# A change to a kernel

A Trainium2 kernel in raw Bass. Each change is traced through the code before it is run; then its result is given, and at the end why.

## The inputs

From the reference program:

~~~python
D_MODEL = 1024
BATCH = 1
SEQ = 256
DEPTH = 2
N_EVEN = (DEPTH + 1) // 2
N_ODD = DEPTH // 2
EPS = 1e-6
ROPE_THETA = 10000.0
Q_BLOCK = 128
GDN_HEADS = 4
GDN_DK = 128
GDN_DV = 128
GDN_CONV = 4
GDN_CHUNK = 64
GDN_QK = GDN_HEADS * GDN_DK
GDN_V = GDN_HEADS * GDN_DV
GDN_CONV_CH = 2 * GDN_QK + GDN_V
MOBA_HEADS = 4
MOBA_DH = 128
MOBA_BLOCK = 256
MOBA_TOPK = 3
MOBA_W = MOBA_HEADS * MOBA_DH
HY_SIZES = (GDN_CONV_CH, GDN_V, GDN_HEADS, GDN_HEADS, MOBA_W, MOBA_W, MOBA_W)
HY_IN = sum(HY_SIZES)
HY_SPLITS = tuple(int(i) for i in np.cumsum(HY_SIZES)[:-1])
HY_OUT = GDN_V + MOBA_W
MLA_HEADS = 8
MLA_Q_RANK = 512
MLA_KV_RANK = 256
MLA_NOPE = 128
MLA_ROPE = 64
MLA_V = 128
MLA_IN = MLA_Q_RANK + MLA_KV_RANK + MLA_ROPE
PEER_HEADS = 8
PEER_NKEYS = 128
PEER_EXPERTS = PEER_NKEYS * PEER_NKEYS
PEER_DKEY = 256
PEER_TOPK = 16
PEER_TOK_CHUNK = 128
GRID_W = 64
HEAD_DIM = 64
ATT_Q_HEADS = 8
ATT_KV_HEADS = 2
ATT_Q_W = ATT_Q_HEADS * HEAD_DIM
HY_WIDTH = 512
HY_ORDER = 2
def setup_inputs(seed=0):
    out = dict(first_inputs(seed))
    for name, value in second_inputs(seed + 1).items():
        if name != "x":
            out[name + "_2"] = value
    return out
def setup_inputs(seed=0):
    import zlib
    import numpy as np
    out = dict(_drawn_inputs(seed))
    spreads = {}
    factors = {'norm_mix': 4.912,
     'norm_ffn': 3.372,
     'gdn_o_norm': 6.533,
     'mla_q_norm': 8.0,
     'mla_kv_norm': 8.0,
     'ln_mix_2': 3.016,
     'attn_qnorm_2': 8.0,
     'attn_knorm_2': 8.0,
     'hy_b1_2': 5.589,
     'hy_b2_2': 4.136,
     'hy_b3_2': 3.303,
     'hy_freq_2': 8.0,
     'gla_b_lr_2': 2.879,
     'gla_onorm_2': 6.891,
     'ln_x_2': 8.0,
     'ln_mem_2': 8.0,
     'x_qnorm_2': 8.0,
     'x_knorm_2': 8.0,
     'ln_mlp_2': 3.728}
    for name, (base, spread) in spreads.items():
        noise = np.random.default_rng([zlib.crc32(name.encode()), seed]).standard_normal(out[name].shape)
        drawn = base * np.exp(spread * noise) if base else spread * noise
        out[name] = jnp.asarray(drawn.astype(out[name].dtype))
    for name, factor in factors.items():
        out[name] = (out[name] * factor).astype(out[name].dtype)
    return out
~~~

## The kernel

This version passes the check below. Parts that the changes do not touch are left out, as marked.

~~~python
from contextlib import ExitStack
import concourse.bass as bass
from concourse import mybir
import numpy as np
F32 = mybir.dt.float32
F32R = mybir.dt.float32r
I32 = mybir.dt.int32
U32 = mybir.dt.uint32
ALU = mybir.AluOpType
ACT = mybir.ActivationFunctionType
AX = mybir.AxisListType.X
P = 128
# ... lines 13 to 17 left out
DEPTH = 2
# ... lines 19 to 101 left out
    def nth(self, eng, name, n=1):
        k = (str(eng.engine), name)
        self.seen[k] = self.seen.get(k, 0) + n
        return self.seen[k]
def two_blocks(nc, a, upto=99):
    ctx = ExitStack()
    with ctx:
        S = Signals(nc, ctx)
# ... lines 110 to 116 left out
        with nc.sbuf_tensor("big", [P, NKEY * T], F32) as big:
# ... lines 118 to 166 left out
        TE, VE, SE, GE, SP = nc.tensor, nc.vector, nc.scalar, nc.gpsimd, nc.sync
# ... lines 168 to 189 left out
        before = {}
# ... lines 191 to 393 left out
        def split_low():
# ... lines 395 to 398 left out
            VE.tensor_tensor(piece(p, ring_r), w, high_part(p, w).bitcast(F32), ALU.subtract)\
# ... lines 400 to 405 left out
        def split_x_dve(src, x_low, x_high):
            for c in range(0, src.shape[1], 2):
                VE.wait_ge(S["x_high"], S.nth(VE, "x_high"))
                VE.tensor_tensor(x_low[:, c:c + 2, :], src[:, c:c + 2, :], x_high[:, c:c + 2, :].bitcast(F32),
                                 ALU.subtract).then_inc(S["x_split"], 1)
# ... lines 411 to 513 left out
        def shifted_norm_dve(rs, scale, shift, x_low, x_high):
            norm_dve()
            for c in range(DC + 2):
# ... lines 517 to 519 left out
                if c >= 2:
# ... lines 521 to 524 left out
                    VE.scalar_tensor_tensor(out=x_low[:, u, :], in0=h[:, u, :], scalar=shift[:, u:u + 1],
                        in1=x_high[:, u, :].bitcast(F32), op0=ALU.add, op1=ALU.subtract).then_inc(S[signal], 1)
                    if u % 2 == 0:
                        VE.wait_ge(S[signal], S.nth(VE, signal))
        def norm_split_dve(rs, scale, x_low, x_high):
            norm_dve()
            for c in range(0, DC + 2, 2):
# ... lines 532 to 535 left out
                if c >= 2:
# ... lines 537 to 539 left out
                    VE.tensor_tensor(x_low[:, u, :], h[:, u, :], x_high[:, u, :].bitcast(F32), ALU.subtract)\
# ... lines 541 to 660 left out
            VE.tensor_reduce(st[:, o:o + 2], t, AX, ALU.max).then_inc(S["dve_step"], 1)
# ... lines 662 to 768 left out
        def plan_peer(L):
            if L == DEPTH - 1:
# ... lines 771 to 774 left out
        def plan_second(L):
# ... lines 776 to 800 left out
            if L < DEPTH - 1:
# ... lines 802 to 805 left out
            if L < DEPTH - 1:
# ... lines 807 to 932 left out
        def reduced_dve(dst, ang, shift, turns, name):
            VE.tensor_scalar(turns, ang, 1 / TWO_PI, shift / TWO_PI, ALU.mult, ALU.add).then_inc(S["dve_step"], 1)
            VE.wait_ge(S["dve_step"], S.nth(VE, "dve_step"))
            VE.tensor_scalar(turns, turns, MAGIC, MAGIC, ALU.add, ALU.subtract).then_inc(S["dve_step"], 1)
# ... lines 937 to 947 left out
                VE.tensor_scalar(dst, dst, shift, None, ALU.add).then_inc(S["dve_step"], 1)
# ... lines 949 to 952 left out
            VE.tensor_copy(posf, pos_in).then_inc(S["dve_step"], 1)
# ... lines 954 to 981 left out
                VE.tensor_tensor(q[:, c0:c0 + n, :], q[:, c0:c0 + n, :], bc(cosv), ALU.mult).then_inc(S["dve_step"],
                    1)
# ... lines 984 to 990 left out
        def hybrid_places():
# ... lines 992 to 1022 left out
            z.t1, z.t2 = uvr[:, 5120:5376], uvr[:, 5376:5632]
# ... lines 1024 to 1325 left out
        def hybrid_dve():
# ... lines 1327 to 1354 left out
            VE.tensor_copy(z.bb[:, :, 0:4], z.ba[:, :, 0:4]).then_inc(S["dve_step"], 1)
# ... lines 1356 to 1364 left out
            VE.tensor_scalar(z.beta, z.bb[:, :, 0:4], 1.0, None, ALU.add).then_inc(S["dve_step"], 1)
# ... lines 1366 to 1368 left out
            VE.tensor_scalar(z.nbeta, z.beta, -1.0, None, ALU.mult).then_inc(S["dve_step"], 1)
# ... lines 1370 to 1374 left out
            VE.tensor_scalar(z.g, z.g, -1.0, None, ALU.mult).then_inc(S["dve_step"], 1)
# ... lines 1376 to 1393 left out
            VE.tensor_tensor(split8(z.decT), t, lastdim(gcv[:, :, 0:4], GC), ALU.subtract).then_inc(S["gate_sums"], 1)
# ... lines 1395 to 1409 left out
            VE.tensor_tensor(z.dec, z.dec, lastdim(by8(z.nbeta), GC), ALU.mult).then_inc(S["dve_step"], 1)
# ... lines 1411 to 1441 left out
            for r in range(ROUNDS):
# ... lines 1443 to 1448 left out
                if r == 1:
                    rope_angles_dve(0, z.cos, z.sin, z.pos, z.t1, z.t2)
# ... lines 1451 to 1458 left out
            def new_values(c):
# ... lines 1460 to 1462 left out
                VE.tensor_tensor(z.vnew[rows], z.u[rows, 4 * m_:4 * m_ + 4, :], t[rows],
                    ALU.subtract).then_inc(S["v_new"], 1)
# ... lines 1465 to 1513 left out
        def latent_angles_dve(step):
# ... lines 1515 to 1522 left out
            if step == 0:
                VE.tensor_copy(n, pos_in).then_inc(S["dve_step"], 1)
# ... lines 1525 to 1528 left out
                scalars(n, n, MAGIC, MAGIC, ALU.add, ALU.subtract)
# ... lines 1530 to 1532 left out
            elif step == 2:
                scalars(n, r, 1 / TWO_PI, 0.25, ALU.mult, ALU.add)
                scalars(n, n, MAGIC, MAGIC, ALU.add, ALU.subtract)
# ... lines 1536 to 1788 left out
        LOW_PHASE = ((0,) * EXPERTS,) * DEPTH
        HIGH_PHASE = ((0, 0, 0),) * DEPTH
# ... lines 1791 to 1794 left out
        experts_high = [high_places(L) for L in range(DEPTH)]
# ... lines 1796 to 1826 left out
        def peer_pe(L):
# ... lines 1828 to 1897 left out
            for m_ in range(NKEY):
                outputs(m_)
                if L == DEPTH - 1 and m_ in NET_PE:
# ... lines 1901 to 1923 left out
        def peer_act(L):
# ... lines 1925 to 1979 left out
            for m_ in range(HIGHS, NKEY):
# ... lines 1981 to 1986 left out
                if L == DEPTH - 1 and m_ in NET_ACT:
# ... lines 1988 to 2006 left out
        def peer_dve(L):
# ... lines 2008 to 2021 left out
            for t in range(TM):
# ... lines 2023 to 2025 left out
                VE.tensor_copy(z.i, z.iu).then_inc(S["dve_step"], 1)
# ... lines 2027 to 2032 left out
                VE.tensor_scalar(z.pv, z.pu, 4, None, ALU.logical_shift_right).then_inc(S["dve_step"], 1)
                VE.wait_ge(S["dve_step"], S.nth(VE, "dve_step"))
                VE.tensor_scalar(z.pu, z.pu, 15, None, ALU.bitwise_and).then_inc(S["dve_step"], 1)
                VE.wait_ge(S["dve_step"], S.nth(VE, "dve_step"))
                VE.tensor_copy(z.pa, z.pv).then_inc(S["dve_step"], 1)
                VE.wait_ge(S["dve_step"], S.nth(VE, "dve_step"))
                VE.tensor_copy(z.pb, z.pu).then_inc(S["dve_step"], 1)
# ... lines 2040 to 2047 left out
                    VE.tensor_reduce(dst, z.eq, AX, ALU.add).then_inc(S["dve_step"], 1)
                    VE.wait_ge(S["dve_step"], S.nth(VE, "dve_step"))
                signal = "top_shifted" if t == TM - 1 else "dve_step"
                VE.tensor_tensor(gate, z.top, z.top[:, :, 0:1].to_broadcast([P, PEER_H, 16]),
                    ALU.subtract).then_inc(S[signal], 1)
# ... lines 2053 to 2057 left out
                VE.tensor_reduce(z.sum, z.gates[t], AX, ALU.add).then_inc(S["dve_step"], 1)
# ... lines 2059 to 2101 left out
            def v_low(m_):
                e = NKEY + m_
                VE.wait_ge(S["expert_high"], NE * L + e + 1)
                VE.tensor_tensor(expert_low(L, e), expert(L, e), expert_high(L, e).bitcast(F32), ALU.subtract)\
                    .then_inc(S["v_split"], 1)
                VE.wait_ge(S["product_high"], NKEY * L + m_ + 1)
                VE.tensor_tensor(prod_low[m_ % PRODUCTS], chunks[:, m_, :], prod_high[m_ % PRODUCTS].bitcast(F32),
                                 ALU.subtract).then_inc(S["product_split"], 1)
# ... lines 2110 to 2113 left out
            for m_ in range(HIGHS, NKEY):
# ... lines 2115 to 2117 left out
                if L == DEPTH - 1 and m_ in NET_DVE:
# ... lines 2119 to 2151 left out
        def peer_sp(L):
# ... lines 2153 to 2161 left out
            for e in range(NE):
# ... lines 2163 to 2177 left out
                if L == DEPTH - 1 and m_ + MOD_LAG == NET_LOAD:
# ... lines 2179 to 2183 left out
        def peer_pool(L):
            for j in range(NKEY):
                GE.wait_ge(S["expert_high"], NE * L + j + 1)
                GE.tensor_tensor(expert_low(L, j), expert(L, j), expert_high(L, j).bitcast(F32), ALU.subtract)\
# ... lines 2188 to 2201 left out
        def load_weight(i):
            kc, n = weights[i][2:4]
            if i - RING >= 0 and i - RING in weight_done:
                SP.wait_ge(S[weight_done[i - RING][0]], weight_done[i - RING][1])
            if weights[i][5] is None:
                dst = ring_slot(i)[:, 0:kc * n].rearrange("p (c n) -> p c n", c=kc)
                SP.dma_start(dst, weights[i][1]).then_inc(S[f"weights_in_{i % RING}"], 16)
            else:
                for r0, nr, c0, nc_, part in weights[i][5]:
                    dst = ring_slot(i)[r0:r0 + nr, c0:c0 + nc_]
                    if len(part.shape) == 3:
                        dst = dst.rearrange("p (c n) -> p c n", c=part.shape[1])
                    SP.dma_start(dst, part).then_inc(S[f"weights_in_{i % RING}"], 16)
        def tables_sp():
            SP.wait_ge(S["experts_used"], NKEY * DEPTH)
            SP.dma_start(hyc, a["hyena_tables"]).then_inc(S["tables_in"], 16)
        def ones_sp():
            SP.dma_start(consts[:, 0:2 * P], a["consts"][:, 0:2 * P]).then_inc(S["ones_in"], 16)
        def x_sp():
            SP.dma_start(x, a["xT"].rearrange("(c p) n -> p c n", p=P)).then_inc(S["x_in"], 16)
        def inputs_sp():
            for dst, src in ((consts[:, 2 * P:], a["consts"][:, 2 * P:]),
                             (pos_in, a["positions"].partition_broadcast(P)),
                             (zh.al[:, 0:4], a["gdn_a_log"].partition_broadcast(P)),
                             (zh.al[:, 4:8], a["gdn_dt_bias"].partition_broadcast(P))):
                SP.dma_start(dst, src).then_inc(S["inputs_in"], 16)
        def windows_sp():
            SP.wait_ge(S["mix_split"], 4)
            SP.dma_start(hyc[:, 2048:4096], a["hyena_tables"][:, 2048:4096]).then_inc(S["tables_in"], 16)
        hyc = uvr[:, 0:4096]
        h_fwd = hyc[:, 0:1024].rearrange("p (m n) -> p m n", m=TM)
        h_inv = hyc[:, 1024:2048].rearrange("p (k t) -> p k t", k=4)
        h_win = hyc[:, 2048:3072].rearrange("p (m n) -> p m n", m=TM)
        h_winb = hyc[:, 3072:4096].rearrange("p (m n) -> p m n", m=TM)
        def second_places():
            z, r = Z(), Scratch(True)
            r.more = 6152
            z.sq, z.rs6 = r.mat(8), r.mat(6)
            z.rs = z.rs6[:, 0:4, :]
            after_norm = (r.at, r.more)
            z.ya, z.yb, z.yc = r.mat(4), r.mat(4), r.mat(4)
            after_y = (r.at, r.more)
            z.F = r.get(4096).rearrange("p (o w k n) -> p o w k n", o=2, w=2, k=2)
            z.sinv = r.get(8)
            after_f = (r.at, r.more)
            back = lambda to: rewind(r, to)
            z.h1, z.h2, z.ang, z.turns, z.net = (uvr[:, 6152 + T * k:6152 + T * (k + 1)] for k in range(5))
            z.P, z.Q, z.A = (r.get(2048).rearrange("p (m o n) -> p m o n", m=TM, o=2) for _ in range(3))
            halves = lambda v: [v[:, 0:512], v[:, 512:1024]]
            row = lambda m: big[:, SCR + after_norm[0] + 1024 * m:SCR + after_norm[0] + 1024 * m + 1024]
            z.fb, z.mags = [halves(row(0)), halves(row(1))], [halves(row(2)), halves(r.get(1024))]
            at = lambda lo, n: big[:, SCR + lo:SCR + lo + n]
            parts = lambda v: v.rearrange("p (c n) -> p c n", n=T)
            tokens = lambda v: v.rearrange("p (m n) -> p m n", m=TM)
            base = after_f[0]
            z.q, z.k = parts(at(base, 1024)), parts(at(base + 1024, 512))
            z.v = tokens(at(base + 1536, 256))
            z.p = [parts(at(base + 1792 + 512 * i, 512)) for i in range(2)]
            z.pt = [parts(at(base + 2816 + 512 * i, 512)) for i in range(2)]
            z.st, z.tmp = at(base + 3840, 8), parts(at(base + 3848, 512))
            pad_at = base + 4360
            z.pad = at(pad_at, 12 * 258).rearrange("p (c n) -> p c n", n=258)
            u_at = pad_at + 12 * 258
            z.u0, z.u12 = parts(at(u_at, 1024)), parts(uvr[:, 6152:8200])
            z.u = [z.u0[:, c, :] for c in range(4)] + [z.u12[:, c, :] for c in range(8)]
            z.go = parts(at(u_at + 1024, 1024))
            assert u_at + 2048 <= SCR_N
            z.gq, z.gv = parts(at(0, 1024)), tokens(at(1024, 1024))
            rs_at = DC * T
            z.lr = at(rs_at, T)
            z.aT = [at(rs_at + T, 1024).rearrange("p (g n) -> p g n", g=8)]
            z.e = z.aT[0].rearrange("p (m g) n -> p m (g n)", m=TM)
            z.t2 = z.rs6[:, 4:6, :]
            z.ut = tokens(at(base, 1024))
# ... lines 2276 to 2281 stand in the diff
            z.ei = [parts(at(base + 1024 + 512 * d, 512)) for d in range(2)]
            z.kt = tokens(at(base + 2048, 512))
            z.dec = at(base + 2560, 16).rearrange("p (d g c) -> p d g c", d=2, g=2)
            z.kd = [tokens(at(base + 4096 + 512 * d, 512)) for d in range(2)]
            z.S = [at(base + 5120 + 1024 * d, 1024).rearrange("p (g c n) -> p g c n", g=2, c=NCH) for d in range(2)]
            f_at = after_y[0]
            z.gates = [parts(hyc[:, 2048:4096]), parts(at(f_at, 2048)), parts(at(f_at + 2048, 2048))]
            z.mix = z.gates[0]
            z.y = (z.ya, z.yb, z.yc)
            split_at_ = lambda lo, n: rest_r[:, lo:lo + n].rearrange("p (c n) -> p c n", n=T)
            z.y_high = [split_at_(base + 1024 * k, 1024) for k in range(3)]
            z.y_low = [split_at_(after_norm[0] + 1024 * k, 1024) for k in range(3)]
            z.mix_high, z.mix_low = split_at_(base + 3072, 2048), split_at_(base + 5120, 2048)
            z.mn, z.mn_low = parts(uvr[:, 6152:8200]), parts(uvr_r[:, 6152:8200])
            z.mn_high, z.mem_rs = split_at_(SCR_N - 2168, 2048), z.rs6[:, 5:6, :]
            assert base + 7168 <= SCR_N - 2168
            back(after_norm)
            z.xk, z.xq = r.mat(8), r.mat(8)
            z.xv = r.get(2048).rearrange("p (m n) -> p m n", m=TM)
            z.xp = [r.mat(2) for _ in range(2)]
            z.xpt = [r.mat(2) for _ in range(2)]
            z.xst = r.get(8)
            back(after_norm)
            z.act_high, z.act_low = parts(r.split(D_FF // P * T)), parts(r.split(D_FF // P * T))
            z.h_high = parts(uvr_r[:, 4104:4104 + DC * T])
            z.relu = [parts(uvr[:, 6152 + i * 512:6152 + (i + 1) * 512]) for i in range(2)]
            z.act = [parts(uvr[:, 7176 + i * 512:7176 + (i + 1) * 512]) for i in range(2)]
            first_at = r.at - 2 * (D_FF // P) * T
            z.act_pairs = rest_r[:, first_at:r.at].rearrange("p (w c n) -> p c w n", w=2, n=T)
            return z
        def rewind(r, to):
            r.at, r.more = to
        z2 = second_places()
        def open_dve():
            VE.tensor_copy(small[:, 1:2], small[:, 0:1]).then_inc(S["places_free"], 1)
            VE.wait_ge(S["places_free"], S.nth(VE, "places_free"))
        net_tiles = {}
        def net_weights(L):
            i = net_slot[L]
            return ring_slot(i)[:, 0:FT + P]
        def net_pe(L, k):
            z = z2
            if k == 0:
                i = net_slot[L]
                TE.wait_ge(S[f"weights_in_{i % RING}"], weights_in(i))
            else:
                TE.wait_ge(S["net_ready"], 2 * L + 1)
            if L == 0 and k == 0:
                TE.wait_ge(S["tables_back"], 32)
            w = net_weights(L)
            b = acquire("act")
            lhs, rhs = ((w[0:33, FT:FT + 64], C["zpos"][0:33, :]),
                        (w[0:64, FT + 64:FT + 128], z.h1[0:64, :]))[k]
            mm(ps[0:64, b, 0:T], lhs, rhs, start=True, stop=True).then_inc(S["tile_for_act"], 1)
            frees(b, "net_out")
            net_tiles[L, k] = b, acquired["act"]
        def net_act(L, k):
            z = z2
            taken["act"] += 1
            SE.wait_ge(S["net_angles"], S.nth(SE, "net_angles"))
            SE.activation((z.h1, z.h2)[k][0:64, :], z.ang[0:64, :], ACT.Sin).then_inc(S["net_ready"], 1)
            SE.wait_ge(S["net_ready"], S.nth(SE, "net_ready"))
        def net_dve(L, k):
            z = z2
            if k == 0:
                VE.memset(z.h2[64:65, :], 1.0).then_inc(S["dve_step"], 1)
                VE.wait_ge(S["dve_step"], S.nth(VE, "dve_step"))
            else:
                VE.wait_ge(S["net_ready"], 2 * L + 1)
            b, n = net_tiles[L, k]
            VE.wait_ge(S["tile_for_act"], n)
            VE.tensor_scalar(z.net[0:64, :], ps[0:64, b, 0:T], V[("hy_b1", "hy_b2")[k]][0:64, L:L + 1],
                V["hy_freq"][0:64, 2 * L + k:2 * L + k + 1], ALU.add, ALU.mult).then_inc(S["net_out"], 1)
            VE.wait_ge(S["net_out"], S.nth(VE, "net_out"))
            reduced_dve(z.ang[0:64, :], z.net[0:64, :], 0.0, z.turns[0:64, :], "net_angles")
        def filter_pe(L):
            z = z2
# ... lines 2359 to 2390 left out
        def filter_act(L):
            z = z2
# ... lines 2393 to 2401 left out
            spectra = [z.F[:, o, w, k, :] for o in range(2) for w in range(2) for k in range(2)]
# ... lines 2403 to 2413 left out
        def filter_dve(L):
            z = z2
# ... lines 2416 to 2421 left out
            for o in range(2):
                for t in range(TM):
# ... lines 2424 to 2429 left out
                    VE.tensor_tensor(z.Q[:, t, o, :], b, f, ALU.subtract).then_inc(S["filter_ready"], 1)
# ... lines 2431 to 2447 left out
        def mixer_linears(L):
            z = z2
# ... lines 2450 to 2453 left out
            yield from split_steps("hyena_in", x_high, x_low, DC, 1536, "act", "hyena_in")
# ... lines 2455 to 2468 left out
        def mixers_pe(L):
            z = z2
# ... lines 2471 to 2505 left out
            def logits():
                TE.wait_ge(S["lr_in"], expected["lr_in"])
                TE.wait_ge(S[f"weights_in_{net % RING}"], weights_in(net))
                for d in range(2):
# ... lines 2510 to 2514 left out
                    frees(b, "logits")
                last_use(net, ("logits", expected["logits"]))
            for o in range(2):
# ... lines 2518 to 2525 left out
                if o == 0:
                    linear()
                    logits()
                TE.wait_ge(S["probs_turned"], turned)
                for part in range(2):
                    for k in range(2):
# ... lines 2532 to 2536 left out
                        frees(b, "u_spectrum")
                linear()
                pair = [acquire("dve") for _ in range(2)]
                for part in range(2):
                    TE.wait_ge(S["y_spectrum"], S.nth(TE, "y_spectrum"))
                    for b, c0 in zip(pair, (0, 2)):
                        for c in (c0, c0 + 1):
                            for k in range(2):
                                m = mm(ps[:, b, (c - c0) * T:(c - c0 + 1) * T], z.Y[:, part, k, c * P:(c + 1) * P],
# ... lines 2546 to 2626 left out
        def mixers_act(L):
            z = z2
# ... lines 2629 to 2664 left out
            for o in range(2):
# ... lines 2666 to 2674 left out
                evict_act([z.U[:, w, k, :] for w in range(2) for k in range(2)], frees="u_spectrum", n=4)
# ... lines 2676 to 2713 left out
            split_x_act(z.y[2], z.y_high[2])
            gate_in(2, 1)
            split_x_act(z.mn, z.mn_high, "h_part")
            for q in range(2, 4):
                gate_in(2, q)
            logs_and_exps()
            for _ in range(6):
                split_high()
            for j in range(4):
                SE.wait_ge(S["mixed"], S.nth(SE, "mixed"))
                pair = slice(2 * j, 2 * j + 2)
                SE.activation(z.mix_high[:, pair, :], z.mix[:, pair, :], ACT.Copy).then_inc(S["mix_high"], 1)
                SE.wait_ge(S["mix_high"], S.nth(SE, "mix_high"))
        def mixers_dve(L):
            z = z2
            open_dve()
            VE.memset(z.pad[:, :, 0:1], 0.0).then_inc(S["dve_step"], 1)
            VE.wait_ge(S["dve_step"], S.nth(VE, "dve_step"))
            VE.memset(z.pad[:, :, 257:258], 0.0).then_inc(S["dve_step"], 1)
            VE.wait_ge(S["dve_step"], S.nth(VE, "dve_step"))
            for _ in range(5):
                split_low()
            norm_dve()
            VE.scalar_tensor_tensor(out=z.q, in0=z.q, scalar=V["att_qn"][:, L:L + 1], in1=z.rs6[:, 0:4, :],
                op0=ALU.mult, op1=ALU.mult).then_inc(S["dve_step"], 1)
            VE.wait_ge(S["dve_step"], S.nth(VE, "dve_step"))
            VE.scalar_tensor_tensor(out=z.k, in0=z.k, scalar=V["att_kn"][:, L:L + 1], in1=z.rs6[:, 4:6, :],
                op0=ALU.mult, op1=ALU.mult).then_inc(S["gqa_normed"], 1)
            VE.wait_ge(S["gqa_normed"], S.nth(VE, "gqa_normed"))
            split_low()
            if L == 0:
                VE.wait_ge(S["tables_back"], 32)
            rotate_dve(z.q, 4, C["axcos"], C["axsin"], z.tmp, "dve_step")
            rotate_dve(z.k, 2, C["axcos"], C["axsin"], z.tmp, "k_rotated")
            VE.memset(z.lr[0:64, :], 1.0).then_inc(S["lr_ones"], 1)
            VE.wait_ge(S["lr_ones"], S.nth(VE, "lr_ones"))
            split_low()
            def out(i):
                VE.tensor_copy(z.ya[:, i, :], take("dve")[:, 0:T]).then_inc(S["o_out"], 1)
                VE.wait_ge(S["o_out"], S.nth(VE, "o_out"))
            w = V["hy_conv"][:, 36 * L:36 * L + 36].rearrange("p (c j) -> p c j", j=3)
            def conv_tap(j, lo, hi):
                for c in range(lo, hi):
                    src = z.pad[:, c, j:j + T]
                    if j == 0:
                        VE.tensor_scalar(z.u[c], src, w[:, c, 0:1], None, ALU.mult).then_inc(S["dve_step"], 1)
                    else:
                        VE.scalar_tensor_tensor(out=z.u[c], in0=src, scalar=w[:, c, j:j + 1],
                                                in1=z.u[c], op0=ALU.mult, op1=ALU.add).then_inc(S["dve_step"], 1)
                VE.wait_ge(S["dve_step"], S.nth(VE, "dve_step", hi - lo))
            def between(i):
                split_low()
                if i == 3:
                    VE.wait_ge(S["hyena_in"], S.nth(VE, "hyena_in", 2))
                if 3 <= i < 6:
                    conv_tap(i - 3, 0, 4)
                if i == 5:
                    VE.tensor_copy(small[:, 1:2], small[:, 0:1]).then_inc(S["conv_in"], 1)
                    VE.wait_ge(S["conv_in"], S.nth(VE, "conv_in"))
            attention_pairs_dve(HEADS, z.p, 64 ** -0.5, z.st, out, between)
            VE.wait_ge(S["hyena_in"], S.nth(VE, "hyena_in", 4))
            for j in range(3):
                conv_tap(j, 4, 12)
            split_low()
            for d in range(2):
                VE.tensor_copy(z.e[:, :, d * T:(d + 1) * T],
                    take("dve").rearrange("p (m n) -> p m n", m=TM)).then_inc(S["logits"], 1)
                VE.wait_ge(S["logits"], S.nth(VE, "logits"))
            VE.tensor_scalar(z.lg, z.e, 0.0, None, ALU.min).then_inc(S["dve_step"], 1)
            VE.wait_ge(S["dve_step"], S.nth(VE, "dve_step"))
            VE.scalar_tensor_tensor(out=z.e, in0=z.e, scalar=-1.0, in1=z.e, op0=ALU.mult,
                op1=ALU.max).then_inc(S["logit_abs"], 1)
            VE.wait_ge(S["logit_abs"], S.nth(VE, "logit_abs"))
            for o in range(2):
# ... lines 2788 to 2802 stand in the diff
                for c in range(4):
                    v = z.u0[:, c, :]
                    VE.tensor_scalar(v, v, skip[:, c:c + 1], None, ALU.mult).then_inc(S["dve_step"], 1)
                VE.wait_ge(S["dve_step"], S.nth(VE, "dve_step", 4))
                for c0 in (0, 2):
                    t = take("dve")
                    for c in (c0, c0 + 1):
                        v = z.u0[:, c, :]
                        signal = "convolved" if c > c0 else "dve_step"
                        VE.scalar_tensor_tensor(out=v, in0=t[:, (c - c0) * T:(c - c0 + 1) * T],
                            scalar=z.sinv[:,
                            4 * o + c:4 * o + c + 1], in1=v, op0=ALU.mult, op1=ALU.add).then_inc(S[signal], 1)
                        VE.wait_ge(S[signal], S.nth(VE, signal))
                if o == 0:
                    VE.tensor_tensor(z.u0, z.u12[:, 0:4, :], z.u0, ALU.mult).then_inc(S["conv_in"], 1)
                    VE.wait_ge(S["conv_in"], S.nth(VE, "conv_in"))
                    VE.wait_ge(S["logit_ln"], S.nth(VE, "logit_ln"))
                    VE.tensor_tensor(z.lg, z.lg, z.e, ALU.subtract).then_inc(S["dve_step"], 1)
                    VE.wait_ge(S["dve_step"], S.nth(VE, "dve_step"))
                    VE.tensor_scalar(z.lg, z.lg, 1.0 / 16, None, ALU.mult).then_inc(S["g_ready"], 1)
                    VE.wait_ge(S["g_ready"], S.nth(VE, "g_ready"))
                    split_low()
                else:
                    VE.tensor_tensor(z.yb, z.u12[:, 4:8, :], z.u0, ALU.mult).then_inc(S["branches_ready"], 1)
                    VE.wait_ge(S["branches_ready"], S.nth(VE, "branches_ready"))
            for d in range(2):
                VE.wait_ge(S["cum_out"], S.nth(VE, "cum_out"))
                v = z.eb[d].rearrange("p g (c n) -> p g c n", n=GC)
                VE.tensor_copy(z.dec[:, d].unsqueeze(3),
                    v[:, :, :, GC - 1:GC] if d == 0 else v[:, :, :, 0:1]).then_inc(S["dve_step"], 1)
                VE.wait_ge(S["dve_step"], S.nth(VE, "dve_step"))
                VE.scalar_tensor_tensor(out=z.eb[d], in0=z.gq[:, 0:2, :], scalar=64 ** -0.5, in1=z.eb[d],
                    op0=ALU.mult, op1=ALU.mult).then_inc(S["dve_step"], 1)
                VE.wait_ge(S["dve_step"], S.nth(VE, "dve_step"))
                VE.tensor_tensor(z.ei[d], z.ei[d], z.gq[:, 2:4, :], ALU.mult).then_inc(S["dve_step"], 1)
                VE.wait_ge(S["dve_step"], S.nth(VE, "dve_step"))
            VE.wait_ge(S["gla_kt"], S.nth(VE, "gla_kt"))
            for d in range(2):
                VE.wait_ge(S["rem_out"], S.nth(VE, "rem_out"))
                signal = "gla_scaled" if d else "dve_step"
                VE.tensor_tensor(z.kd[d], z.kd[d], z.kt, ALU.mult).then_inc(S[signal], 1)
                VE.wait_ge(S[signal], S.nth(VE, signal))
            for d in range(2):
                for w_ in range(2):
                    dst = z.aT[d].rearrange("p (t g w) n -> p w t g n", t=TM, w=2)[:, w_]
                    VE.tensor_tensor(dst, take("dve").rearrange("p (t g n) -> p t g n", t=TM, g=2),
                        C["upto" if d == 0 else "later"].unsqueeze(1).unsqueeze(1).to_broadcast([P, TM, 2,
                        P]), ALU.mult).then_inc(S["intra"], 1)
                    VE.wait_ge(S["intra"], S.nth(VE, "intra"))
            split_low()
            for d in range(2):
                order = range(NCH) if d == 0 else range(NCH - 1, -1, -1)
                order = list(order)
                VE.memset(z.S[d][:, :, order[0], :], 0.0).then_inc(S["dve_step"], 1)
                VE.wait_ge(S["dve_step"], S.nth(VE, "dve_step"))
                v = {odd: take("dve") for odd in ((1, 0) if d == 0 else (0, 1))}
                for g in range(2):
                    for c, nx in zip(order, order[1:]):
                        o = (2 * g + c // 2) * P
                        signal = "state_in" if g == 1 and nx in order[-2:] else "dve_step"
                        VE.scalar_tensor_tensor(out=z.S[d][:, g, nx, :], in0=z.S[d][:, g, c, :],
                            scalar=z.dec[:, d, g, c:c + 1], in1=v[c % 2][:,
                            o:o + P], op0=ALU.mult, op1=ALU.add).then_inc(S[signal], 1)
                        VE.wait_ge(S[signal], S.nth(VE, signal))
            VE.tensor_scalar(small[:, 2:3], small[:, 0:1], 1.0, None, ALU.mult).then_inc(S["gla_states"], 1)
            VE.wait_ge(S["gla_states"], S.nth(VE, "gla_states"))
            split_low()
            i, mem = mem_tile(L)
            norm_dve()
            for c in range(DC):
                VE.scalar_tensor_tensor(out=z.mn[:, c, :], in0=mem[:, c, :],
                    scalar=V["ln_mem"][:, 8 * L + c:8 * L + c + 1], in1=z.mem_rs[:, 0, :], op0=ALU.mult, op1=ALU.mult)\
                    .then_inc(S["h_part"], 1)
            VE.wait_ge(S["h_part"], S.nth(VE, "h_part", DC))
            VE.tensor_copy(small[:, 1:2], small[:, 0:1]).then_inc(S["mem_ready"], 1)
            VE.wait_ge(S["mem_ready"], S.nth(VE, "mem_ready"))
            split_low()
            norm_dve()
            VE.scalar_tensor_tensor(out=z.yc, in0=z.yc, scalar=V["gla_on"][:, L:L + 1], in1=z.rs, op0=ALU.mult,
                op1=ALU.mult).then_inc(S["dve_step"], 1)
            VE.wait_ge(S["dve_step"], S.nth(VE, "dve_step"))
            VE.tensor_tensor(z.yc, z.yc, z.go, ALU.mult).then_inc(S["branches_ready"], 1)
            VE.wait_ge(S["branches_ready"], S.nth(VE, "branches_ready"))
            split_low()
            for k in range(3):
                split_x_dve(z.y[k], z.y_low[k], z.y_high[k])
            split_low()
            split_low()
            split_x_dve(z.mn, z.mn_low, z.mn_high)
            split_low()
            split_low()
            for i in range(3):
                for j in range(4):
                    if j % 2 == 0:
                        split_low()
                    VE.wait_ge(S["gate_in"], S.nth(VE, "gate_in"))
                    t = take("dve").rearrange("p (c n) -> p c n", c=2)
                    g, m = z.gates[i][:, 2 * j:2 * j + 2, :], z.mix[:, 2 * j:2 * j + 2, :]
                    if i == 0:
                        VE.tensor_tensor(m, t, g, ALU.mult).then_inc(S["branch_in"], 1)
                        VE.wait_ge(S["branch_in"], S.nth(VE, "branch_in"))
                    else:
                        VE.tensor_tensor(z.t2, t, g, ALU.mult).then_inc(S["branch_in"], 1)
                        VE.wait_ge(S["branch_in"], S.nth(VE, "branch_in"))
                        signal = "mixed" if i == 2 else "dve_step"
                        VE.tensor_tensor(m, m, z.t2, ALU.add).then_inc(S[signal], 1)
                        VE.wait_ge(S[signal], S.nth(VE, signal))
            split_x_mix(z)
        def split_x_mix(z):
            for j in range(4):
                VE.wait_ge(S["mix_high"], S.nth(VE, "mix_high"))
# ... lines 2914 to 2919 stand in the diff
            keys = split_steps("x_k", z.mn_high, z.mn_low, DC, D, "act", "projections", first="x_split")
            values_of = split_tm_steps("x_v", z.mn_high, z.mn_low, D, "act", "projections")
            next(keys)
            next(keys)
            split_linear("mix_out", z.mix_high, z.mix_low, DC, D, "dve", "residual_in", first="mix_split")
            next(keys)
            block_norm_pe(z.sq)
            next(keys)
            next(values_of)
            norm_pe([[2 * i, 2 * i + 1] for i in range(4)], 8, C["ones"], z.sq)
            next(values_of)
            queries = split_steps("x_q", z.h_high, h_low, DC, D, "act", "xq_in", first="x_split")
            def query_sums(i):
                norm_pe([[2 * i, 2 * i + 1]], 2, C["ones"], z.sq)
            def scores(i):
                TE.wait_ge(S["xq_ready"], S.nth(TE, "xq_ready"))
                b = acquire("dve")
                for t in range(TM):
                    for k in range(2):
                        m = mm(ps[:, b, t * T:(t + 1) * T], z.xq[:, 2 * i + k, t * P:(t + 1) * P],
                               z.xk[:, 2 * i + k, :], start=(k == 0), stop=(k == 1))
                m.then_inc(S["tile_for_dve"], 1)
                frees(b, "exps")
                score_banks.append(b)
            turned = {}
            def turn(i):
                TE.wait_ge(S["probs_ready"], S.nth(TE, "probs_ready"))
                b = acquire("act")
                for j in range(TM):
                    for t in range(TM):
                        m = TE.transpose(ps[:, b, j * T + t * P:j * T + (t + 1) * P],
                                         z.xp[i % 2][:, t, j * P:(j + 1) * P], C["ident"])
                m.then_inc(S["tile_for_act"], 1)
                frees(b, "probs_turned")
                turned[i] = expected["probs_turned"]
            def values(i):
                TE.wait_ge(S["probs_turned"], turned[i])
                TE.wait_ge(S["projections"], values_in[i])
                b = acquire("dve")
                for k in range(2):
                    m = value_product(z.xv, slice(i * T + k * P, i * T + (k + 1) * P), b, k, z.xpt[i % 2])
                m.then_inc(S["tile_for_dve"], 1)
                frees(b, "o_out")
            heads_out[L] = expected.get("o_out", 0)
            next(queries)
            next(queries)
            TE.wait_ge(S["xk_ready"], S.nth(TE, "xk_ready"))
            query_sums(0)
            next(queries)
            query_sums(1)
            scores(0)
            next(queries)
            query_sums(2)
            scores(1)
            turn(0)
            values_in = {i: expected["projections"] for i in range(2)}
            next(values_of)
            values_in[2] = expected["projections"]
            query_sums(3)
            scores(2)
            turn(1)
            values(0)
            next(values_of)
            values_in[3] = expected["projections"]
            scores(3)
            turn(2)
            values(1)
            values(2)
            turn(3)
            values(3)
            output_steps_pe(split_steps("x_o", z.h_high, h_low, DC, D, "dve", "residual_in", first="x_split"), z.sq)
        def mem_tile(L):
            i = [i for i, w in enumerate(weights) if w[0] == "mem"][L]
            return i, ring_slot(i)[:, 0:DC * T].rearrange("p (c n) -> p c n", c=DC)
        def cross_act(L):
            z = z2
# ... lines 2996 to 3053 left out
        def cross_dve(L):
            z = z2
# ... lines 3056 to 3125 left out
        def mlp_pe(L):
            z = z2
# ... lines 3128 to 3131 left out
            for n, _ in enumerate(out):
                if L < DEPTH - 1 and n in NET_BESIDE:
                    net_pe(L + 1, NET_BESIDE.index(n))
        def mlp_act(L):
            z = z2
# ... lines 3137 to 3142 left out
            for p in range(2, 2 * NF + 2):
                if p < 2 * NF:
                    split_high()
                if L < DEPTH - 1 and p - 2 - NF in NET_BESIDE:
# ... lines 3147 to 3159 left out
        def mlp_dve(L):
            z = z2
# ... lines 3162 to 3164 left out
            for p in range(2, 2 * NF + 3):
                if p < 2 * NF:
                    split_low()
                if p - 2 < NF:
                    i = p - 2
                    VE.wait_ge(S["act_high"], S.nth(VE, "act_high"))
                    VE.tensor_tensor(z.act_low[:, 2 * i:2 * i + 2, :], z.act[i % 2],
                                     z.act_high[:, 2 * i:2 * i + 2, :].bitcast(F32), ALU.subtract)\
                        .then_inc(S["act_split"], 1)
                elif p - NF >= 4 and (p - NF) % 2 == 0:
                    residual_block((p - NF) // 2 - 2)
                if L < DEPTH - 1 and p - 2 - NF in NET_BESIDE:
                    net_dve(L + 1, NET_BESIDE.index(p - 2 - NF))
            x_complete()
        def layer_pe(L):
            filter_pe(L)
            mixers_pe(L)
            cross_pe(L)
            mlp_pe(L)
        def layer_act(L):
            SE.wait_ge(S["x_new"], S.nth(SE, "x_new"))
            if L > 0:
                SE.wait_ge(S["residual_in"], S.nth(SE, "residual_in", DC))
            if L > 0:
                logs_and_exps()
            filter_act(L)
            mixers_act(L)
            cross_act(L)
            mlp_act(L)
        def layer_dve(L):
            filter_dve(L)
            mixers_dve(L)
            cross_dve(L)
            mlp_dve(L)
        plan_mod_early()
        plan_hybrid()
        plan_peer(0)
        plan_mla()
        plan_peer(1)
        for L in range(DEPTH):
            plan_second(L)
        stage = lambda k: upto >= k
        block = ctx.enter_context(nc.Block())
        @block.tensor
        def _(pe):
            if stage(1):
                hybrid_pe()
            if stage(2):
                peer_pe(0)
            if stage(3):
                mla_pe()
            if stage(4):
                peer_pe(1)
            if stage(5):
                close_pe()
            for L in range(DEPTH):
                if stage(6 + L):
                    layer_pe(L)
        @block.scalar
        def _(act):
            if stage(1):
                hybrid_act()
            if stage(2):
                peer_act(0)
            if stage(3):
                mla_act()
            if stage(4):
                peer_act(1)
            if stage(5):
                close_act()
            for L in range(DEPTH):
                if stage(6 + L):
                    layer_act(L)
        @block.gpsimd
        def _(pool):
            if stage(2):
# ... lines 3241 to 3246 stand in the diff
            VE.wait_ge(S["dve_step"], S.nth(VE, "dve_step"))
            VE.memset(small[:, 2:8], 0.0).then_inc(S["inputs_ready"], 1)
            VE.wait_ge(S["inputs_ready"], S.nth(VE, "inputs_ready"))
            if stage(1):
                hybrid_dve()
            if stage(2):
                peer_dve(0)
            if stage(3):
                mod_from_sums_dve()
                mla_dve()
            if stage(4):
                peer_dve(1)
            if stage(5):
                close_dve()
            for L in range(DEPTH):
                if stage(6 + L):
                    layer_dve(L)
            VE.tensor_copy(small[:, 1:2], small[:, 0:1]).then_inc(S["x_final"], 1)
            VE.wait_ge(S["x_final"], S.nth(VE, "x_final"))
        @block.sync
        def _(sp):
            sp.dma_start(vecs[:], a["vecs"]).then_inc(S["vecs_in"], 16)
            for i in range(len(weights)):
                for f in before.get(i, []):
                    if (f not in (tables_sp, windows_sp) and i <= use[0]) or i < use[0]:
                        f()
                if i >= use[0]:
                    break
                if i != net_slot[0]:
                    load_weight(i)
            sp.wait_ge(S["x_final"], 1)
            sp.dma_start(a["out"].rearrange("(c p) n -> p c n", p=P), x).then_inc(S["out_written"], 16)
            sp.wait_ge(S["out_written"], 16)
def laid_out(i):
    f = lambda n: np.asarray(i[n])
    col = lambda v: np.asarray(v).reshape(-1, P).T
    pad = lambda v: np.concatenate([np.asarray(v).reshape(-1, 64)] * 2, 1).T
    w_uq = f("mla_w_uq")[0].reshape(512, MLA_H, 192)
    w_ukv = f("mla_w_ukv")[0].reshape(256, MLA_H, 256)
    w_in = f("w_in_2")
    u = f("peer_u").reshape(DEPTH, NKEY, NKEY, DC, P).transpose(0, 2, 4, 3, 1).reshape(DEPTH, NKEY, P, D)
    v = f("peer_v").reshape(DEPTH, NKEY, NKEY, D).transpose(0, 2, 1, 3)
    vec = dict(
        cond=col(f("c")), norm_mix=col(f("norm_mix")), norm_ffn=col(f("norm_ffn")), mod_b=col(f("mod_b")),
        gdn_conv=f("gdn_conv")[0].reshape(4, 12, P).transpose(2, 1, 0).reshape(P, 48),
        gdn_o_norm=col(f("gdn_o_norm")), q_norm=col(f("mla_q_norm")), kv_norm=col(f("mla_kv_norm")),
        final_norm=col(f("final_norm")), ln_mix=col(f("ln_mix_2")), ln_x=col(f("ln_x_2")),
        ln_mem=col(f("ln_mem_2")), ln_mlp=col(f("ln_mlp_2")), att_qn=pad(f("attn_qnorm_2")),
        att_kn=pad(f("attn_knorm_2")), x_qn=col(f("x_qnorm_2")), x_kn=col(f("x_knorm_2")),
        hy_conv=f("hy_conv_2").reshape(DEPTH, 3, 12, P).transpose(3, 0, 2, 1).reshape(P, 72),
        hy_skip=col(f("hy_skip_2")), gla_on=col(f("gla_onorm_2")), hy_b1=pad(f("hy_b1_2")),
        hy_b2=pad(f("hy_b2_2")), hy_freq=pad(f("hy_freq_2")))
    consts, hyena = constant_tables()
    out = dict(
        xT=f("x")[0].T, memT=f("mem_2")[0].T, positions=f("positions")[0:1],
        vecs=np.concatenate([vec[k] for k in VEC_COLS], 1),
        consts=np.concatenate([consts[k] for k in CONST_COLS], 1), hyena_tables=hyena,
        gdn_a_log=f("gdn_a_log"), gdn_dt_bias=f("gdn_dt_bias"),
        peer_uv=np.concatenate([u, v], 3),
        sub_keys=f("peer_sub_keys").transpose(0, 1, 2, 4, 3).reshape(DEPTH, HP * P, NKEY),
        mla_kr=np.concatenate([f("mla_w_in")[0][:, 768:832]] * 2, 1),
        mla_uqn=w_uq[:, :, :128].reshape(512, -1), mla_uqr=w_uq[:, :, 128:].reshape(512, -1),
        mla_ukn=w_ukv[:, :, :128].reshape(256, -1), mla_uv=w_ukv[:, :, 128:].reshape(256, -1),
        att_kdup=np.concatenate([w_in[:, :, 512:576]] * 2 + [w_in[:, :, 576:640]] * 2, 2),
        gla_lrdup=np.concatenate([w_in[:, :, 3840:3856]] * 2 + [w_in[:, :, 3856:3872]] * 2, 2))
    for k in ("mod_w", "hy_w_in", "hy_w_out", "mla_w_in", "mla_w_out", "peer_w_q", "w_in_2", "hy_w1_2", "hy_w2_2",
              "hy_w3_2", "hy_b3_2", "gla_w_lr_2", "gla_b_lr_2", "w_br_attn_2", "w_br_hyena_2", "w_br_gla_2",
              "w_out_2", "x_wq_2", "x_wk_2", "x_wv_2", "x_wo_2", "mlp_w1_2", "mlp_w2_2"):
        out[k] = f(k)
    out["hy_w_out"] = np.concatenate([out["hy_w_out"][:, D // 2:], out["hy_w_out"][:, :D // 2]], 1)
    return {k: np.ascontiguousarray(v) for k, v in out.items()}
def kernel(**inputs):
    import concourse.bacc as bacc
    from concourse.bass_utils import run_bass_kernel_spmd
# ... lines 3321 to 3328 left out
~~~

## The check

Each version is built for the chip and then run in the instruction-level simulator with its race detector on. The run must end, and the outputs must be finite and agree with the reference within bounds. A version can fail by a data race, a semaphore race, a deadlock, NaN or inf, wrong values, a read of memory that it has not written, or a refusal by the build. The simulator fills memory that was never written with NaN and refuses most reads of bytes that still belong to an earlier tile. The race detector takes semaphore waits and drains, with what follows from them, as order. Queue order serves between TensorE's matmuls and transposes, except in the row-tile case below; on another engine it does not order a compute instruction's write after an earlier compute instruction's read, whatever the distance. It also counts as data races, when nothing orders them, two engines on one PSUM bank and 32-partition quadrant, reads included; two matmuls from different row tiles of one tiling mode into one bank and quadrant; and two Pool instructions in which different Q7 cores both read or both write the same 16 partitions, the cores being counted from each operand's start partition. A wait on an engine's compute instruction covers its earlier compute instructions. Most reads of SBUF or PSUM bytes last written under another tensor's name are refused, padding included.

## Change 1, to the kernel above

~~~diff
--- before.py
+++ after.py
@@ -2276,6 +2276,7 @@
             z.U = at(base + 1024, 2048).rearrange("p (w k n) -> p w k n", w=2, k=2)
             z.Y = at(pad_at, 2048).rearrange("p (w k n) -> p w k n", w=2, k=2)
             z.t1 = z.ut
+            z.cross = at(pad_at + 2048, 1024).rearrange("p (k n) -> p k n", k=2)
             z.lg = tokens(at(base + 3072, 1024))
             z.aT.append(z.lg.rearrange("p m (g n) -> p (m g) n", n=P))
             z.eb = [parts(at(base + 512 * d, 512)) for d in range(2)]
@@ -2788,15 +2789,13 @@
                 Ur, Us, Fr, Fi = z.U[:, 0], z.U[:, 1], z.F[:, o, 0], z.F[:, o, 1]
                 VE.wait_ge(S["u_spectrum"], S.nth(VE, "u_spectrum", 2))
                 VE.tensor_tensor(z.Y[:, 0], Ur, Fr, ALU.mult).then_inc(S["dve_step"], 1)
-                VE.tensor_tensor(z.Y[:, 1], Ur, Fi, ALU.mult).then_inc(S["dve_step"], 1)
                 VE.wait_ge(S["u_spectrum"], S.nth(VE, "u_spectrum", 2))
                 VE.tensor_tensor(z.t1, Us, Fi, ALU.mult).then_inc(S["dve_step"], 1)
-                VE.wait_ge(S["dve_step"], S.nth(VE, "dve_step", 3))
+                VE.wait_ge(S["dve_step"], S.nth(VE, "dve_step", 2))
                 VE.tensor_tensor(z.Y[:, 0], z.Y[:, 0], z.t1, ALU.add).then_inc(S["y_spectrum"], 1)
                 VE.wait_ge(S["y_spectrum"], S.nth(VE, "y_spectrum"))
-                VE.tensor_tensor(z.t1, Us, Fr, ALU.mult).then_inc(S["dve_step"], 1)
-                VE.wait_ge(S["dve_step"], S.nth(VE, "dve_step"))
-                VE.tensor_tensor(z.Y[:, 1], z.t1, z.Y[:, 1], ALU.subtract).then_inc(S["y_spectrum"], 1)
+                VE.wait_ge(S["cross_terms"], 2 * (2 * L + o + 1))
+                VE.tensor_tensor(z.Y[:, 1], z.cross, z.Y[:, 1], ALU.subtract).then_inc(S["y_spectrum"], 1)
                 VE.wait_ge(S["y_spectrum"], S.nth(VE, "y_spectrum"))
                 split_low()
                 skip = V["hy_skip"][:, 8 * L + 4 * o:8 * L + 4 * o + 4]
@@ -2914,6 +2913,14 @@
                 pair = slice(2 * j, 2 * j + 2)
                 VE.tensor_tensor(z.mix_low[:, pair, :], z.mix[:, pair, :], z.mix_high[:, pair, :].bitcast(F32),
                                  ALU.subtract).then_inc(S["mix_split"], 1)
+        def mixers_pool(L):
+            z = z2
+            for o in range(2):
+                Ur, Us, Fr, Fi = z.U[:, 0], z.U[:, 1], z.F[:, o, 0], z.F[:, o, 1]
+                GE.wait_ge(S["u_spectrum"], S.nth(GE, "u_spectrum", 2))
+                GE.tensor_tensor(z.Y[:, 1], Ur, Fi, ALU.mult).then_inc(S["cross_terms"], 1)
+                GE.wait_ge(S["u_spectrum"], S.nth(GE, "u_spectrum", 2))
+                GE.tensor_tensor(z.cross, Us, Fr, ALU.mult).then_inc(S["cross_terms"], 1)
         heads_out = {}
         def cross_pe(L):
             z = z2
@@ -3241,6 +3248,9 @@
                 peer_pool(0)
             if stage(4):
                 peer_pool(1)
+            for L in range(DEPTH):
+                if stage(6 + L):
+                    mixers_pool(L)
         @block.vector
         def _(dve):
             VE.memset(small[:, 0:2], EPS).then_inc(S["dve_step"], 1)
~~~

### Trace

1. Hunks in order.
 - `second_places`: adds `z.cross = at(pad_at + 2048, 1024)` as [P, 2, 512]. It lies in `big`, and no tensor grows.
 - `mixers_dve`: removes the DVE product `Ur*Fi` into `z.Y[:, 1]` and the product `Us*Fr` into `z.t1`. The `dve_step` wait goes from 3 to 2. A wait on `cross_terms` is added, and the last subtract reads `z.cross`.
 - New `mixers_pool(L)`: two GpSimd multiplies per `o`, gated by `u_spectrum` and incrementing `cross_terms`.
 - Pool block: calls `mixers_pool` for L = 0, 1 after `peer_pool(1)`.

2. Shapes and legality. `z.U` and `z.F[:, o, w]` give [P, 2, 512], and so do `z.Y[:, 1]` and `z.cross`. All are SBUF slices of `big`, starting at partition 0. The Trainium skill's PSUM page forbids GpSimd any PSUM operand, and there is none here. `z.cross` ends at pad_at + 3072, and `u_at = pad_at + 12 * 258` = pad_at + 3096, so it stays clear of `z.u0`.

3. Arithmetic. Before, Y1 = Us*Fr − Ur*Fi. Now Pool writes `Ur*Fi` to `z.Y[:, 1]` and `Us*Fr` to `z.cross`, and DVE computes `z.cross - z.Y[:, 1]`. The value is the same. `z.Y[:, 0]` still gets Ur*Fr + Us*Fi.

4. `dve_step` counts. There are two increments (`z.Y[:, 0]` and `z.t1`), then `nth(VE, "dve_step", 2)`. The third increment moved to Pool, and the fourth left with its own wait. The count balances.

5. `cross_terms` counts. Pool makes 2 increments per `o`. DVE waits for `2 * (2 * L + o + 1)`: L=0 gives 2 and 4, L=1 gives 6 and 8. Only Pool increments it, and each value needs both instructions of that trip, in whatever order they finish. No ambiguity.

6. `u_spectrum` counts. ACT evicts 4 pieces per `o` (`n=4`): the two w=0 halves, then the two w=1 halves. `nth` is keyed by engine, so Pool waits for 2 and 4, then 6 and 8, with a last wait of 16 at L=1. This matches DVE's waits. Pool reads `Ur` after the first pair and `Us` after the second. There is no deadlock: Pool waits only on ACT, and ACT does not visibly wait on Pool except through DVE's `y_spectrum`.

7. Can Pool at `o = 1` overwrite `z.Y[:, 1]` or `z.cross` while the `o = 0` readers are busy? DVE's subtract increments `y_spectrum`, PE waits for it and multiplies, and DVE takes that tile and then increments `conv_in` after forming the new `z.u0`. The second spectrum depends on that `z.u0`, so `u_spectrum` 6 comes after those reads. It closes. The same chain protects `z.U` from ACT's next eviction.

8. What about `z.U` being overwritten as `z.ei`, `z.kt` and similar after `o = 1`? Pool's last read precedes `cross_terms` 4, which precedes DVE's second `y_spectrum`. PE waits on both `y_spectrum` counts before its inverse products of the second `part`. DVE's `branches_ready` also follows. The cumulative-sum work whose results ACT writes there follows the PE loop. This closes on the visible order.

9. Who else uses the bytes Pool writes at `o = 0`? `z.Y` is at pad_at and `z.pad` is `at(pad_at, 12 * 258)`, so both share the same start.
 - `z.Y[:, 1]` covers pad_at+1024 to pad_at+2048. Channel c of the pad starts at 258c, so this covers the end of channel 3 (774 to 1032) through most of channel 7 (1806 to 2064).
 - `z.cross` covers 2048 to 3072, which is the end of channel 7 through most of channel 11 (2838 to 3096).
 These are nearly exactly channels 4 to 11.

10. When are channels 4 to 11 last read? DVE runs `conv_tap(j, 4, 12)` for j = 0, 1, 2 after `attention_pairs_dve`, reading `z.pad[:, c, j:j + T]`. That is 24 instructions, and each batch of 8 ends in a `dve_step` wait. Before the change, the only visible writer of `z.Y` was DVE, after those waits, so the overlap was ordered on one engine. Now the first writer of `z.Y[:, 1]` is Pool, and its only gate is `u_spectrum` >= 2.

11. Does `u_spectrum` 2 follow those taps? The spectrum input is `z.u0`, channels 0 to 3. These are finished inside `between(5)`: `conv_tap(i - 3, 0, 4)` runs for i = 3, 4, 5 and then `conv_in` is incremented. That `conv_in` precedes the rest of the attention and all 24 later taps, so it orders only the first four channels. From there PE turns `z.u0` and ACT evicts it (`probs_turned`). PE then runs `linear()` and `logits()`, waits `TE.wait_ge(S["probs_turned"], turned)`, and forms the spectrum. ACT evicts that into `z.U`.

12. Could `logits()` carry the order? It waits for `lr_in` and the net weights, and its tiles are freed by `"logits"`. DVE increments that after the taps, but PE does not visibly wait for it before the spectrum products. `lr_ones` comes before attention, so it proves nothing either.

13. Could the wait on `hyena_in` help? DVE's `nth(VE, "hyena_in", 4)` shows that ACT had written the pad channels before DVE reads them. It is a wait by DVE on ACT, which is the wrong direction for holding Pool back.

14. Could a split carry it? DVE calls `split_low()` once after the taps, and a PE `linear()` needing exactly that piece would wait for it. Five pieces are split up front, one more after the q/k norms and one after `lr_ones`, then one per `between`. The splits therefore appear to run ahead of use, and the `linear()` before the spectrum probably uses an earlier piece. The exact mapping, and lines 2518-2525 and 2532-2536 of PE, are left out.

15. Could ACT itself wait for `logit_abs` before evicting the spectrum? DVE increments it after the taps, so that would close the question. Lines 2666-2674 are left out. DVE collects `logit_ln` only near the end of the `o = 0` trip, which leaves ACT free to do the exp and ln after the eviction. No printed line puts that wait first.

16. Finding: at L = 0, o = 0, Pool's writes to `z.Y[:, 1]` and `z.cross` and DVE's taps on channels 4 to 11 share bytes, and no printed wait connects them. The Trainium skill's overview states that engines run in parallel and synchronise only through semaphores, so program position in DVE's stream gives Pool nothing. If Pool lands early, the taps also read wrong values, but the unordered pair is met first.

17. Weighing. Counts, arithmetic, shapes and later reuse all close. The open item is the reuse of the pad bytes by an engine that does not wait for the convolution's later channels; an unseen ACT or PE wait could still cover it. The forecast is a data race between GpSimd's write and VectorE's reads of `z.pad`.

Verdict before the run: it fails with a data race (chance of passing: 27 in 100).

### Result

The version failed with a data race.

~~~text
RaceCondition: Single-core race (core 0)
WRITE(big) without proper synchronization with prior op READ(big) which is DVE instruction #2149, but this WRITE is only synchronized with DVE instructions through #2146.
Prior Instruction I-34457 : DVE TensorScalarPtr wait:S[hyena_in]>=6 out=[dt.float32@uvr_set+6152:[[8200, 128], [1, 256]]] in=[dt.float32@big_set+28440:[[32768, 128], [1, 256]], dt.float32@vecs_sb_set+287:[[373, 128], [1, 1]]] op0=AluOpType.mult reverse0=False op1=AluOpType.bypass reverse1=False apply_transpose=False is_tensor_scalar_addr=False is_scalar_tensor_tensor=False is_tensor_tensor_scan=False negate_second_output=False  update:S[dve_step]++1
Current Instruction I-30088 :  PL TensorTensor wait:S[u_spectrum]>=2 out=[dt.float32@big_set+28432:[[32768, 128], [1, 1024]]] in=[dt.float32@big_set+24072:[[32768, 128], [1, 1024]], dt.float32@big_set+19968:[[32768, 128], [1, 1024]]] op=AluOpType.mult  update:S[cross_terms]++1
~~~

## Trying a fix

Step 16 found this race. The WRITE at 28432 is Pool's `Ur*Fi` into `z.Y[:, 1]`, waiting only for `u_spectrum` 2; DVE #2149 at 28440 is the first tap of pad channel 4, beyond the covered #2146. Pool needs a DVE signal after all taps: `logit_abs`.

~~~diff
--- before.py
+++ after.py
@@ -2916,4 +2916,5 @@
         def mixers_pool(L):
             z = z2
+            GE.wait_ge(S["logit_abs"], S.nth(GE, "logit_abs"))
             for o in range(2):
                 Ur, Us, Fr, Fi = z.U[:, 0], z.U[:, 1], z.F[:, o, 0], z.F[:, o, 1]
~~~

DVE increments `logit_abs` once per layer, after waiting for all 24 taps and before waiting for the spectrum. Pool's counts are therefore 1 and 2, and both Pool outputs follow the pad reads. DVE does not need Pool to reach that signal, so no deadlock cycle appears. The second trip follows the first through `y_spectrum` and `conv_in`. The remaining risk is an unseen user of `logit_abs` or a later reuse of `z.U`, both unlikely. Chance of passing: 90 in 100.

The patched version passed the check.

The run confirms that `logit_abs` orders Pool's writes after the taps and that no second fault shows; the patched version was not run on a chip. The patch cures the fault and keeps both products on Pool. It also holds Pool through the two `logits` copies, `z.lg` and the `logit_abs` instruction, which the pad reads do not require. By the printed code, a signal placed right after the last `conv_tap` batch would order the same writes after the taps; that version was not run.

## Why change 1 failed

The deciding rule is in the Trainium skill's overview: engines run in parallel, and unsynced access to the same memory is a real hazard. Before the change DVE wrote `z.Y[:, 1]` itself, after the `dve_step` wait that ends each batch of eight taps. On a chip an early Pool write would feed products to the taps; whether it lands early is not run.

The trace in hindsight. The forecast was right, and by the real cause. Steps 9 to 11 decided it, and they hold.

Steps 12, 14 and 15 left open whether an unseen PE or ACT wait carried the order; "through #2146" settles that none did for this pair. Step 14's "appear to run ahead of use" was a guess, and step 8 leaned on left-out lines. The patched version shows no race in the reuse that steps 7 and 8 closed. The overlap of `z.cross` with channels 7 to 11 is not named in the message; the same added wait orders it.

To carry over. When a write into reused scratch moves from the engine that also read the old contents to another engine, list every last read of those bytes and check that the waits the new engine makes before its first write to them follow all of those reads, not only the reads that feed its own inputs.
